# A change to a kernel

A Trainium2 kernel in raw Bass. Each change is traced through the code before it is run; then its result is given, and at the end why.

## The inputs

From the reference program:

~~~python
D_MODEL = 1024
BATCH = 1
SEQ = 256
DEPTH = 2
GRID_W = 64
CTX_LEN = 256
N_MIXERS = 2
N_ATTN_LAYERS = (DEPTH + 1) // 2
N_LRU_LAYERS = DEPTH // 2
HEAD_DIM = 64
N_HEADS = 16
N_KV_HEADS = 4
GROUP = N_HEADS // N_KV_HEADS
WINDOW = 128
ATTN_BLOCK = 128
ROPE_THETA = 10000.0
D_RNN = 1280
LRU_BLOCKS = 16
LRU_BLOCK_W = D_RNN // LRU_BLOCKS
CONV_W = 4
CONV_LEFT = 2
LRU_C = 8.0
N_EXPERTS = 64
TOP_K = 8
N_GROUPS = 8
TOPK_GROUPS = 4
D_EXPERT = 256
ROUTED_SCALE = 2.5
MOE_BLOCK = 128
RMS_EPS = 1e-6
kernel_name = 'hybrid_swa_sink_rglru_moe_dit'
~~~

The reference program's inputs, by name, type and shape:

~~~text
x: float32 [1, 256, 1024]
c: float32 [1, 1024]
ctx: float32 [1, 256, 1024]
c_ctx: float32 [1024]
ada_w: float32 [2, 1024, 6144]
ada_b: float32 [2, 6144]
norm1_g: float32 [2, 1024]
norm2_g: float32 [2, 1024]
attn_w_qkv: float32 [1, 1024, 1536]
attn_w_o: float32 [1, 1024, 1024]
attn_sink: float32 [1, 16]
lru_w_in: float32 [1, 1024, 2560]
lru_conv_w: float32 [1, 4, 1280]
lru_conv_b: float32 [1, 1280]
lru_wa: float32 [1, 2, 16, 80, 80]
lru_ba: float32 [1, 2, 1280]
lru_wx: float32 [1, 2, 16, 80, 80]
lru_bx: float32 [1, 2, 1280]
lru_lam: float32 [1, 2, 1280]
lru_w_out: float32 [1, 1280, 1024]
moe_router_w: float32 [2, 1024, 64]
moe_router_bias: float32 [2, 64]
moe_w_gate: float32 [2, 64, 1024, 256]
moe_w_up: float32 [2, 64, 1024, 256]
moe_w_down: float32 [2, 64, 256, 1024]
shared_w_gate: float32 [2, 1024, 256]
shared_w_up: float32 [2, 1024, 256]
shared_w_down: float32 [2, 256, 1024]
final_g: float32 [1024]
~~~

## The kernel

This version passes the check below. Parts that the changes do not touch are left out, as marked.

~~~python
import math
import concourse.bass as bass
from concourse import mybir
from contextlib import ExitStack
F32 = mybir.dt.float32
BF16 = mybir.dt.bfloat16
F32R = mybir.dt.float32r
I32 = mybir.dt.int32
U32 = mybir.dt.uint32
ALU = mybir.AluOpType
ACT = mybir.ActivationFunctionType
AX = mybir.AxisListType
P = 128
D = 1024
KD = D // P
# ... lines 16 to 18 left out
LAT_TILES = SEQ // P
TILES = TOK // P
# ... lines 21 to 23 left out
GRID_W = 64
# ... lines 25 to 29 left out
QD = HEADS * HD
# ... lines 31 to 41 left out
EXPERTS = 64
TOPK = 8
# ... lines 44 to 46 left out
FE = 256
KF = FE // P
# ... lines 49 to 51 left out
DEST, GAIN = 1, 2
# ... lines 53 to 57 left out
NBMAX = max_blocks(TILES) + 12
# ... lines 59 to 67 left out
class Chain:
    def __init__(self, eng, sem):
        self.eng, self.sem, self.n = eng, sem, 0
# ... lines 71 to 76 left out
class Core:
    def __init__(self, nc, stack, ins, table, out):
        self.nc, self.stack, self.ins, self.out = nc, stack, ins, out
        self.table_dram = table
        self.mod_rows = nc.dram_tensor("mod_rows", (2, 2, NMOD * D), F32, kind="Internal").ap()
        self.h2_rows = nc.dram_tensor("h2_rows", (TOK, D), F32, kind="Internal").ap()
        self.y_rows = nc.dram_tensor("y_rows", (TOK * TOPK, D), F32, kind="Internal").ap()
        self.mod_layer = 0
        self.sems = []
    def sem(self, name):
        self.sems.append(self.nc.alloc_semaphore(name=name))
        return self.sems[-1]
# ... lines 89 to 94 left out
    def mod_slots(self, first, n):
        return self.mods[:, first:first + n, :] if first < 8 else self.mods_rest[:, first - 8:first - 8 + n, :]
    def mod(self, t, m):
        return self.mod_slots(MOD_SLOT[self.mod_layer][t // LAT_TILES][m], 1)[:, 0, :]
    def mod_source(self, layer, stream, a, b):
        rows = self.mod_rows[layer, stream, a * D:b * D]
        return rows.partition_broadcast(P).rearrange("p (m d) -> p m d", d=D)
    def field(self, name, rows=P):
        a, b = FIELD[name]
        return self.table[0:rows, a:b]
# ... lines 105 to 116 stand in the diff
        part = self.groups[n][1]
        return {0: (slice(64, 128), "norm1_g", 2), 2: (slice(0, 64), "norm2_g", 0)}.get(part)
    def smalls(self):
        return sum(4 + (2 if self.scaled(n) else 0) for n in range(len(self.groups)))
    def load_small(self, q):
        ins = self.g.ins
        for n, (layer, part) in enumerate(self.groups):
            for j in range(self.TILES):
                c0 = part * self.W + j * 512
                q.dma_start(self.row[32 * j:32 * j + 32, n, :], ins["ada_b"][layer, c0:c0 + 512].partition_broadcast(32)).then_inc(self.small, 16)
            if self.scaled(n):
                _, name, first = self.scaled(n)
                for j in range(2):
                    rows = slice(32 * (first + j), 32 * (first + j) + 32)
                    q.dma_start(self.gains[rows, :], ins[name][layer, j * 512:j * 512 + 512].partition_broadcast(32)).then_inc(self.small, 16)
    def load(self, q, m):
        n, k = divmod(m, KD)
        layer, part = self.groups[n]
# ... lines 135 to 146 stand in the diff
        last.then_inc(self.used, 1)
    def finish(self, dve, n):
        dve.wait_ge(self.small, 16 * self.smalls())
        dve.wait_ge(self.used, KD * (n + 1))
        dve.tensor_tensor(self.row[:, n, :], self.g.ps[:, self.bank, :], self.row[:, n, :], ALU.add).then_inc(self.added, 1)
        dve.wait_ge(self.added, n + 1)
        if self.scaled(n):
            r = self.scaled(n)[0]
            dve.scalar_tensor_tensor(self.row[r, n, :], self.row[r, n, :], 1.0, self.gains[r, :], ALU.add, ALU.mult).then_inc(self.ready, 1)
        else:
            dve.sem_inc(self.ready, 1)
    def store(self, q, n):
        layer, part = self.groups[n]
        q.wait_ge(self.ready, n + 1)
        for s in range(2):
            for j in range(self.TILES):
                c0 = part * self.W + j * 512
                q.dma_start(self.g.mod_rows[layer, s:s + 1, c0:c0 + 512], self.row[32 * j + s:32 * j + s + 1, n, :]).then_inc(self.stored, 16)
    def wait_stored(self, q, n):
        q.wait_ge(self.stored, 16 * 2 * self.TILES * (n + 1))
def ada_phase(g):
    nc, ins = g.nc, g.ins
    with ExitStack() as st:
# ... lines 170 to 176 stand in the diff
        with nc.Block() as block:
            @block.sync
            def _(sp):
                sp.dma_start(craw[:, 0, :], ins["c"].rearrange("o (p k) -> p (o k)", k=KD)).then_inc(c_ready, 16)
# ... lines 181 to 194 left out
            def _(act):
                act.wait_ge(c_ready, 32)
                act.wait_ge(cs_clear, 1)
                for s in range(2):
                    act.activation(g.cs[:, :, s], craw[:, s, :], ACT.Silu).then_inc(c_silu, 1)
# ... lines 200 to 217 left out
                dve.tensor_copy(g.before_bf[:], g.field("before"))
# ... lines 219 to 224 left out
class NormRows:
    def __init__(self, g, tag, shift, gain):
        self.g, self.shift, self.gain = g, shift, gain
        self.squared, self.rooted = g.sem(tag + "_squared"), g.sem(tag + "_rooted")
        self.steps, self.ready = g.sem(tag + "_steps"), g.sem(tag + "_ready")
    def act(self, act, t):
# ... lines 231 to 233 left out
        act.activation(g.root[:, t:t + 1], g.sumsq[:, t:t + 1], ACT.Sqrt, bias=g.eps[:, 0:1], scale=1.0 / D).then_inc(self.rooted, 1)
    def dve(self, dve, t):
# ... lines 236 to 239 left out
        rows = dve.scalar_tensor_tensor(h, g.x[:, t, :], g.rstd[:, t:t + 1], self.gain(t), ALU.mult, ALU.mult)
        if self.shift is None:
            rows.then_inc(self.ready, 1)
            return
        rows.then_inc(self.steps, 1)
        dve.wait_ge(self.steps, 2 * t + 2)
        dve.tensor_tensor(h, h, self.shift(t), ALU.add).then_inc(self.ready, 1)
def qkv_phase(g, qT, kT, v):
# ... lines 248 to 252 left out
    with ExitStack() as st:
        sb = lambda n, s, d=F32: st.enter_context(nc.sbuf_tensor(n, s, d))
# ... lines 255 to 262 left out
        ada = AdaGroups(g, "ada1", [(0, 1), (0, 2)], 5, [wide(g.mods[:, 0:2, :]), wide(g.mods[:, 2:4, :]), wide(g.h[:, 2:4, :])],
                        g.h[:, 1, :].rearrange("p (n c) -> p n c", c=512), g.h[:, 0, 512:1024])
# ... lines 265 to 283 left out
        with nc.Block() as block:
            @block.sync
            def _(sp):
                src = ins["attn_w_qkv"][0].rearrange("(p k) n -> p k n", k=KD)
                for n, (c, k0, k1) in enumerate(parts):
# ... lines 289 to 291 left out
                    if c < NCH - 2:
                        half, a = divmod(c, 2)
                        for s in range(2):
                            c0 = half * HALF_Q + s * (HALF_Q // 2) + a * (CH // 2)
                            sp.dma_start(w[:, c % 2, k0:k1, s * (CH // 2):(s + 1) * (CH // 2)],
                                         src[:, k0:k1, c0:c0 + CH // 2]).then_inc(done, 16)
# ... lines 298 to 404 left out
            def _(pe):
# ... lines 406 to 435 left out
                for m, (kind, i) in enumerate(chunks):
                    if m >= 2:
                        pe.wait_ge(turned_a if m % 2 else turned_v, m // 2)
                    for t in range(TILES):
                        src = qk[:, t, (QD if kind == "k" else 0) + i * P:(QD if kind == "k" else 0) + (i + 1) * P]
                        last = pe.transpose(g.ps[:, 6 + m % 2, t * P:(t + 1) * P], src, g.ident)
                    last.then_inc(turned, 1)
def attention_phase(g, qT, kT, v, o):
# ... lines 444 to 449 left out
    with ExitStack() as st:
        sb = lambda n, s, d=F32: st.enter_context(nc.sbuf_tensor(n, s, d))
# ... lines 452 to 463 left out
        with nc.Block() as block:
# ... lines 465 to 546 left out
            def _(act):
                def copy(w):
# ... lines 549 to 552 left out
                    act.activation(probT[:, w % 2, k0:TOK], g.ps[:, T_BANK + w % 2, k0:TOK], ACT.Copy).then_inc(evac_a, 1)
# ... lines 554 to 572 left out
def project_phase(g, tag, w_dram, kp, nk, tiles, srcT=None, src=None, spare=None):
    rows = kp if srcT is None else srcT.shape[0]
    nc = g.nc
    with ExitStack() as st:
        sb = lambda n, s, d=F32: st.enter_context(nc.sbuf_tensor(n, s, d))
        w = sb(tag + "_w", [rows, nk, D])
        if srcT is None:
            srcT = sb(tag + "_srcT", [P, KD, tiles * P])
        gated = src[:, 0:2, :] if src is not None else sb(tag + "_gated", [P, 2, D])
        WG = 2
        late_mods = MOD_LOADS1[2:] if g.mod_layer else []
        mod_in = g.sem(tag + "_mod_in")
        w_ready = [g.sem(f"{tag}_w_ready{i}") for i in range(nk // WG)]
        turned, done, h_stored = g.sem(tag + "_turned"), g.sem(tag + "_done"), g.sem(tag + "_h_stored")
        hturned, hT_done = g.sem(tag + "_hturned"), g.sem(tag + "_hT_done")
        g.h_stored, g.h_stores = h_stored, tiles
# ... lines 589 to 595 stand in the diff
            bufs = [qs[:, 4 * m:4 * m + 4, :].rearrange("p m c -> p (m c)") for m in range(2)] + [ks[:].rearrange("p a b c -> p (a b c)")]
            ada = AdaGroups(g, "ada2", [(1, 0)], 2, bufs, vs[:, 0:2, :].rearrange("p a b -> p (a b)")[:, None, :],
                            vs[:, 2:4, :].rearrange("p a b -> p (a b)"))
        with nc.Block() as block:
            def pad(eng, first):
                for i in range(first, nk // WG, 2):
                    eng.memset(w[64:rows, WG * i:WG * (i + 1), :], 0.0).then_inc(padded[first], 1)
            @block.gpsimd
            def _(pool):
                if rows > kp:
# ... lines 606 to 613 left out
            def _(sp):
                for i in range(nk // WG):
                    if rows > kp:
                        sp.wait_ge(padded[i % 2], i // 2 + 1)
                    sp.dma_start(w[0:kp, WG * i:WG * (i + 1), :], w_dram[:, WG * i:WG * (i + 1), :]).then_inc(w_ready[i], 16)
# ... lines 619 to 659 left out
            def _(act):
                for dst, stream, r0, r1 in late_mods:
                    act.dma_start(g.mod_slots(dst, r1 - r0), g.mod_source(g.mod_layer, stream, r0, r1)).then_inc(mod_in, 16)
                if src is not None:
                    for t in range(tiles):
                        act.wait_ge(turned, t + 1)
                        act.activation(srcT[:, 0:KD // 2, t * P:(t + 1) * P],
                                       g.ps[:, 0, :].rearrange("p (k c) -> p k c", c=P), ACT.Copy).then_inc(turned_a, 1)
                def rows_turned(t):
                    act.wait_ge(hturned, t + 1)
                    for b in range(2):
                        act.activation(g.hT[:, 4 * b:4 * b + 4, t * P:(t + 1) * P],
                                       g.ps[:, b, :].rearrange("p (k c) -> p k c", c=P), ACT.Copy).then_inc(hT_done, 1)
# ... lines 673 to 705 left out
class Routes:
    def __init__(self, sb, layer, tiles):
        n = f"l{layer}_"
        self.slot = sb(n + "slot", [P, tiles, EXPERTS])
        self.entry = sb(n + "entry", [P, tiles, EXPERTS, 3 * PIECES], BF16)
        self.expert = sb(n + "expert", [1, NBMAX], I32)
        self.count = sb(n + "count", [1, 1], I32)
class ExpertWeights:
    def __init__(self, g, sb, layer):
        ins, tag = g.ins, f"m{layer}_"
        self.wgu = g.mods[:].rearrange("p m d -> p (m d)").rearrange("p (q a k f) -> p q a k f", q=2, a=2, f=FE)
        self.wd = sb(tag + "wd", [P, 2, KF, D])
        self.wgu_in = [g.sem(f"{tag}wgu_in{q}") for q in range(2)]
        self.wd_in = [g.sem(f"{tag}wd_in{q}") for q in range(2)]
        self.gate_up_w = [ins[n][layer].rearrange("e (p k) f -> e p k f", k=KD) for n in ("moe_w_gate", "moe_w_up")]
        self.down_w = ins["moe_w_down"][layer].rearrange("e (p j) d -> e p j d", j=KF)
# ... lines 722 to 730 left out
class PairWeights:
    def __init__(self, g, sb, layer):
        ins, tag = g.ins, f"m{layer}_"
        self.wgu = sb(tag + "wgu", [P, 2, 2, 2, KD, FE])
        self.wd = sb(tag + "wd", [P, 2, KF, D])
        self.gate_in, self.up_in = ([g.sem(f"{tag}{n}_in{q}") for q in range(2)] for n in ("gate", "up"))
        self.down_in = g.sem(f"{tag}down_in")
        self.gate_w, self.up_w = (ins[n][layer].rearrange("e (p k) f -> e p k f", k=KD) for n in ("moe_w_gate", "moe_w_up"))
        self.down_w = ins["moe_w_down"][layer].rearrange("e (p j) d -> e p j d", j=KF)
# ... lines 740 to 754 left out
def route_phase(g, layer, tiles, routes, weights):
    nc, ins = g.nc, g.ins
    tag = f"r{layer}"
    E, S = EXPERTS, slots_of(tiles)
    full = tiles * P // S
    with ExitStack() as st:
        sb = lambda n, s, d=F32: st.enter_context(nc.sbuf_tensor(f"{tag}_{n}", s, d))
        sem = lambda n: g.sem(f"{tag}_{n}")
# ... lines 763 to 765 left out
        wd = sb("wd", [P, KF, D])
        rbias = sb("rbias", [P, E])
        act_g = g.h[:, 0, :].rearrange("p (t f) -> p t f", f=FE)
        hid = g.h[:, 1, :].rearrange("p (t f) -> p t f", f=FE)
        hidT = sb("hidT", [P, 2, KF, P])
# ... lines 771 to 791 left out
        w_in, wgu_in, wd_in = sem("w_in"), sem("wgu_in"), sem("wd_in")
        routed, scored, gu_done, silued, hid_s = sem("routed"), sem("scored"), sem("gu_done"), sem("silued"), sem("hid_s")
        turned, hidT_s, y_done, gated_s = sem("hid_turned"), sem("hidT_s"), sem("y_done"), sem("gated_s")
        chain_s, masks, pos_done, nblk_s, ends = sem("chain"), sem("masks"), sem("pos_done"), sem("nblk_s"), sem("ends")
        covers_s, owners, blkstart_s, xadd = sem("covers_s"), sem("owners"), sem("blkstart_s"), sem("xadd")
        GU, POS, ROUTER = 2, 6, 7
        Y = (0, 2 if tiles == TILES else 4)
        ENDS, COUNT = (5 if tiles == TILES else 2), TILES * E
        with nc.Block() as block:
# ... lines 801 to 864 left out
            def _(act):
                act.wait_ge(routed, 1)
                act.activation(score[:], g.ps[:, ROUTER, 0:tiles * E].rearrange("p (t e) -> p t e", e=E), ACT.Sigmoid).then_inc(scored, 1)
                for t in range(tiles):
                    act.wait_ge(gu_done, t + 1)
                    act.activation(act_g[:, t, :], g.ps[:, GU + t, 0:FE], ACT.Silu).then_inc(silued, 1)
                for t in range(tiles):
                    act.wait_ge(turned, t + 1)
                    if t >= 2:
                        act.wait_ge(y_done, t - 1)
                    act.activation(hidT[:, t % 2, :, :], g.ps[:, ROUTER, 0:FE].rearrange("p (j c) -> p j c", c=P), ACT.Copy).then_inc(hidT_s, 1)
            @block.vector
            def _(dve):
                chain = Chain(dve, chain_s)
                def hidden(t):
                    dve.wait_ge(silued, t + 1)
                    dve.tensor_tensor(hid[:, t, :], act_g[:, t, :], g.ps[:, GU + t, FE:2 * FE], ALU.mult).then_inc(hid_s, 1)
                def shared_out(t):
                    dve.wait_ge(y_done, t + 1)
# ... lines 884 to 897 left out
                dve.wait_ge(w_in, 32)
# ... lines 899 to 971 left out
def expert_phase(g, layer, tiles, routes, weights):
    nc, ins = g.nc, g.ins
    tag = f"m{layer}"
    S = slots_of(tiles)
    last_token, last_row = tiles * P - 1, tiles * P * TOPK - 1
    with ExitStack() as st:
        sb = lambda n, s, d=F32: st.enter_context(nc.sbuf_tensor(f"{tag}_{n}", s, d))
        sem = lambda n: g.sem(f"{tag}_{n}")
        wgu, wd, wgu_in, wd_in = weights.wgu, weights.wd, weights.wgu_in, weights.wd_in
        xg = [g.h[0:S, q, :] for q in range(2)]
        CHUNKS = 4
        KC = KD // CHUNKS
        TURN_AT, SLOTS_AT, LATE = 1, 2, 3
        w_hi = sb("w_hi", [P, 2, 2, KD, FE], F32R)
        w_lo = sb("w_lo", [P, 2, 2, KD, FE], F32R)
        x_hi = sb("x_hi", [P, 2, KD, S], F32R)
        x_lo = sb("x_lo", [P, 2, KD, S], F32R)
        onehot = sb("onehot", [P, 2, tiles, S], BF16)
# ... lines 990 to 1005 stand in the diff
        def owner(eng, b):
            return eng.value_load(routes.expert[0:1, bass.ds(b, 1)], min_val=0, max_val=EXPERTS - 1)
        def after_wait(eng):
            eng.sem_inc(issue, 1)
        with nc.Block() as block:
            @block.sync
            def _(sp):
                def gate_up(i, q):
                    b = 2 * i + q
                    e = owner(sp, b)
                    sp.wait_ge(lo_s, CHUNKS * b - CHUNKS)
                    after_wait(sp)
                    weights.gate_up(sp, e, q)
                def down(i, q):
                    b = 2 * i + q
                    e = owner(sp, b)
                    sp.wait_ge(y_done, b - 1)
                    after_wait(sp)
                    weights.down(sp, e, q)
                final = last_pair(sp)
# ... lines 1026 to 1032 left out
                down(final, 0)
                down(final, 1)
            @block.gpsimd
            def _(pool):
                def gather(i, q):
                    b = 2 * i + q
                    pool.wait_ge(idx_s, b + 1)
                    if not (isinstance(i, int) and i == 0):
                        pool.wait_ge(xT_turned, b - 1)
                    after_wait(pool)
                    pool.indirect_dma_start(xg[q], None, g.h2_rows[0:tiles * P, :], bass.IndirectOffsetOnAxis(ap=gidx[q][:, 0:1], axis=0),
# ... lines 1044 to 1051 stand in the diff
                                            bounds_check=last_row, oob_is_err=False).then_inc(scattered[q], 16)
                for q in range(2):
                    pool.memset(xg[q], 0.0).then_inc(zeroed, 1)
                pool.wait_ge(zeroed, 2)
                final = last_pair(pool)
# ... lines 1057 to 1062 left out
                with pool.Fori(1, final + 1) as i:
# ... lines 1064 to 1068 left out
                for q in range(2):
                    pool.wait_ge(scattered[q], 16 * final + 16)
                    after_wait(pool)
                    pool.wait_ge(gathered[q], 16 * final + (32 if q else 48))
                    after_wait(pool)
            @block.tensor
            def _(pe):
                def slots(i, q):
# ... lines 1077 to 1081 left out
                    for t in range(tiles):
                        last = pe.matmul(g.ps[0:S, MB + q, 0:3 * PIECES], onehot[:, q, t, :],
                                         routes.entry[:, t, bass.ds(e, 1), :].rearrange("p o c -> p (o c)"),
                                         start=(t == 0), stop=(t == tiles - 1))
                    last.then_inc(meta_done, 1)
                def turn_tokens(i, q, first=False):
                    b = 2 * i + q
                    pe.wait_ge(gathered[q], 16 * (i + 1))
                    if not first:
                        pe.wait_ge(x_split, 2 * b)
                    after_wait(pe)
                    for k in range(KD):
                        last = pe.transpose(g.ps[:, XB + k // 4, (k % 4) * S:(k % 4 + 1) * S], xg[q][:, k::KD], g.ident[0:S, 0:S])
                    last.then_inc(xT_turned, 1)
# ... lines 1096 to 1111 stand in the diff
                    pe.wait_ge(x_split, 2 * b + 2)
                    if not first:
                        pe.wait_ge(hid_s, b)
                    for c in range(CHUNKS):
                        pe.wait_ge(lo_s, CHUNKS * b + (c + 1))
                        after_wait(pe)
                        for k in range(KC * c, KC * (c + 1)):
                            for n, (x, w) in enumerate(((x_hi, w_hi), (x_lo, w_hi), (x_hi, w_lo))):
                                last = pe.matmul(g.ps[0:S, GU, :].rearrange("p (a f) -> p a f", a=2), x[:, q, k, :],
                                                 w[:, q, :, k, :], start=(k == 0 and n == 0), stop=(k == KD - 1 and n == 2))
                        last.then_inc(chunk_used, 1)
                        if c == TURN_AT:
                            turn_tokens(i + q, 1 - q)
                        if c == SLOTS_AT:
                            slots(i + 1 + q, 1 - q)
                    if not first:
                        down(i - 1 + q, 1 - q, 0, first=(isinstance(i, int) and i == 0 and q == 1))
# ... lines 1129 to 1134 stand in the diff
                    last.then_inc(hid_turned, 1)
                    if not first:
# ... lines 1137 to 1144 stand in the diff
                with pe.Fori(1, final + 1) as i:
                    step(i, 0)
                    step(i, 1)
                for j in range(KF):
                    down(final, 1, j)
            @block.scalar
            def _(act):
                def tokens(i, q):
                    b = 2 * i + q
                    act.wait_ge(xT_turned, b + 1)
                    for n in range(2):
                        act.activation(x_hi[:, q, 4 * n:4 * n + 4, :], g.ps[:, XB + n, 0:4 * S].rearrange("p (k c) -> p k c", c=S), ACT.Copy).then_inc(x_high, 1)
                def split_high(i, q, chunks, first=False):
                    b = 2 * i + q
                    if 0 in chunks:
                        act.wait_ge(wgu_in[q], 32 * (i + 1))
                        if not first:
                            act.wait_ge(chunk_used, CHUNKS * b - CHUNKS)
# ... lines 1163 to 1174 stand in the diff
                    if split:
                        split_high(i + q, 1 - q, range(LATE), first=peeled and q == 0)
                    tokens(i + q, 1 - q)
# ... lines 1178 to 1194 stand in the diff
                step(1, 0, wait_y=False)
                step(1, 1)
                with act.Fori(2, final) as i:
                    step(i, 0)
# ... lines 1199 to 1205 stand in the diff
                    b = 2 * i + q
                    e = owner(dve, b)
                    if wait:
                        dve.wait_ge(meta_done, b - 1)
                    dve.scalar_tensor_tensor(onehot[:, q, :, :], routes.slot[:, :, bass.ds(e, 1)].to_broadcast([P, tiles, S]),
                                             g.table[:, bass.ds(b + FIELD[f"negbase{layer}"][0], 1)],
                                             g.field("iota")[:, None, 0:S].to_broadcast([P, tiles, S]),
                                             ALU.add, ALU.is_equal).then_inc(onehot_s, 1)
                def indices(i, q, wait=True):
                    b = 2 * i + q
                    dve.wait_ge(meta_done, b + 1)
                    if wait:
                        dve.wait_ge(gathered[q], 16 * i)
                    pieces = g.ps[0:S, MB + q, 0:3 * PIECES]
                    dve.tensor_reduce(meta[:, bass.ds(b, 1), :].rearrange("p o c -> p (o c)"), pieces.rearrange("p (c m) -> p c m", m=PIECES),
                                      AX.X, ALU.add).then_inc(meta_v, 1)
                    dve.wait_ge(meta_v, b + 1)
                    dve.tensor_scalar(gidx[q][:], meta[:, bass.ds(b, 1), 0], FAR, None, ALU.add).then_inc(idx_s, 1)
                def tokens(i, q):
                    b = 2 * i + q
                    dve.wait_ge(xT_turned, b + 1)
                    for n in range(2):
                        ks = slice(4 * n, 4 * n + 4)
                        dve.wait_ge(x_high, 2 * b + (n + 1))
                        dve.tensor_tensor(x_lo[:, q, ks, :], g.ps[:, XB + n, 0:4 * S].rearrange("p (k c) -> p k c", c=S),
                                          x_hi[:, q, ks, :].bitcast(F32), ALU.subtract).then_inc(x_split, 1)
                def split_low(i, q, chunks):
                    b = 2 * i + q
                    for c in chunks:
# ... lines 1235 to 1247 stand in the diff
                        split_low(i + q, 1 - q, range(LATE))
                    tokens(i + q, 1 - q)
                    indices(i + 1 + q, 1 - q)
                    first = isinstance(i, int) and i == 0 and q == 0
                    dve.wait_ge(silued, b + 1)
# ... lines 1253 to 1274 stand in the diff
                step(1, 0, first_y=True)
                step(1, 1)
                with dve.Fori(2, final) as i:
                    step(i, 0)
# ... lines 1279 to 1285 stand in the diff
    S = slots_of(tiles)
    last_token, last_row = tiles * P - 1, tiles * P * TOPK - 1
    half = (slice(0, S), slice(S, 2 * S))
    with ExitStack() as st:
        sb = lambda n, s, d=F32: st.enter_context(nc.sbuf_tensor(f"{tag}_{n}", s, d))
        sem = lambda n: g.sem(f"{tag}_{n}")
        wgu, wd = weights.wgu, weights.wd
        xg, ysb = g.h[:, 0, :], g.h[:, 2, :]
        xT = sb("xT", [P, KD, P])
        onehot = sb("onehot", [P, tiles, P], BF16)
        meta = sb("meta", [P, NBMAX // 2, 3])
        gidx = sb("gidx", [P, 1], U32)
        sidx = sb("sidx", [P, 1], U32)
        act_g = sb("act_g", [P, FE])
        hid = sb("hid", [P, FE])
        hidT = sb("hidT", [P, KF, P])
        gathered, scattered, zeroed, issue = sem("gathered"), sem("scattered"), sem("zeroed"), sem("issue")
        onehot_s, meta_done, meta_v, idx_s = sem("onehot_s"), sem("meta_done"), sem("meta_v"), sem("idx_s")
        xT_turned, xT_a, xT_v = sem("xT_turned"), sem("xT_a"), sem("xT_v")
        gate_done, up_done, silued, hid_s = sem("gate_done"), sem("up_done"), sem("silued"), sem("hid_s")
        hid_turned, hidT_s, y_done = sem("hid_turned"), sem("hidT_s"), sem("y_done")
        y_a, y_v, sidx_s = sem("y_a"), sem("y_v"), sem("sidx_s")
        GU, YB, XB, HB, MB = 0, 1, 3, 5, 6
# ... lines 1309 to 1316 left out
        with nc.Block() as block:
            @block.sync
            def _(sp):
                def gate_up(before, q):
# ... lines 1321 to 1323 left out
                    sp.sem_inc(issue, 1)
# ... lines 1325 to 1327 left out
                    sp.sem_inc(issue, 1)
                    for s in range(2):
                        weights.up(sp, experts[s], q, s)
                def down(i):
                    experts = [owner(sp, 2 * i + s) for s in range(2)]
                    sp.wait_ge(y_done, i)
                    sp.sem_inc(issue, 1)
# ... lines 1335 to 1346 left out
            def _(pool):
                def gather(i):
# ... lines 1349 to 1351 left out
                    pool.sem_inc(issue, 1)
                    pool.indirect_dma_start(xg, None, g.h2_rows[0:tiles * P, :], bass.IndirectOffsetOnAxis(ap=gidx[:, 0:1], axis=0),
                                            bounds_check=last_token, oob_is_err=False).then_inc(gathered, 16)
                def scatter(i):
                    pool.wait_ge(y_a, i + 1)
                    pool.wait_ge(y_v, i + 1)
                    pool.wait_ge(sidx_s, i + 1)
                    pool.sem_inc(issue, 1)
                    pool.indirect_dma_start(g.y_rows[0:tiles * P * TOPK, :], bass.IndirectOffsetOnAxis(ap=sidx[:, 0:1], axis=0), ysb, None,
                                            bounds_check=last_row, oob_is_err=False).then_inc(scattered, 16)
                pool.memset(xg, 0.0).then_inc(zeroed, 1)
                pool.wait_ge(zeroed, 1)
# ... lines 1364 to 1374 left out
                pool.sem_inc(issue, 1)
                pool.wait_ge(gathered, 32 * turns + 48)
                pool.sem_inc(issue, 1)
            @block.tensor
            def _(pe):
# ... lines 1380 to 1390 left out
                def turn_tokens(i):
                    pe.wait_ge(gathered, 16 * i + 16)
                    if not peeled(i):
                        pe.wait_ge(xT_a, i)
                        pe.wait_ge(xT_v, i)
                    pe.sem_inc(issue, 1)
                    for k in range(KD):
                        last = pe.transpose(g.ps[:, XB + k // 4, (k % 4) * P:(k % 4 + 1) * P], xg[:, k::KD], g.ident)
                    last.then_inc(xT_turned, 1)
                def project(q, r, a, loaded, done):
                    pe.wait_ge(loaded[q], 32 * r + 32)
                    pe.sem_inc(issue, 1)
# ... lines 1403 to 1442 left out
            def _(act):
                def tokens(i):
                    act.wait_ge(xT_turned, i + 1)
                    act.activation(xT[:, 0:4, :], g.ps[:, XB, :].rearrange("p (k c) -> p k c", c=P), ACT.Copy).then_inc(xT_a, 1)
# ... lines 1447 to 1465 left out
            def _(dve):
# ... lines 1467 to 1476 left out
                def indices(i):
                    dve.wait_ge(meta_done, i + 1)
                    if not peeled(i):
                        dve.wait_ge(gathered, 16 * i)
                    for s in range(2):
                        pieces = g.ps[half[s], MB, 9 * s:9 * s + 9]
                        dve.tensor_reduce(meta[half[s], bass.ds(i, 1), :].rearrange("p o c -> p (o c)"),
                                          pieces.rearrange("p (c m) -> p c m", m=PIECES), AX.X, ALU.add).then_inc(meta_v, 1)
                    dve.wait_ge(meta_v, 2 * i + 2)
                    last = dve.tensor_scalar(gidx[:], meta[:, bass.ds(i, 1), 0], FAR, None, ALU.add)
                    last.then_inc(idx_s, 1)
                def tokens(i):
                    dve.wait_ge(xT_turned, i + 1)
                    dve.tensor_copy(xT[:, 4:8, :], g.ps[:, XB + 1, :].rearrange("p (k c) -> p k c", c=P)).then_inc(xT_v, 1)
# ... lines 1491 to 1515 left out
def combine_phase(g, layer, tiles):
# ... lines 1517 to 1519 left out
    KH = TOPK // 2
    jobs = [(t, part) for t in range(tiles) for part in range(2)]
    with ExitStack() as st:
        sb = lambda n, s, d=F32: st.enter_context(nc.sbuf_tensor(f"{tag}_{n}", s, d))
        rows = sb("rows", [P, 4, KH, D])
# ... lines 1525 to 1528 left out
        src = g.y_rows[0:tiles * P * TOPK, :].rearrange("(t p k) d -> t p k d", p=P, k=TOPK)
# ... lines 1530 to 1592 left out
def lru_in_phase(g, par, uc, gate, hsum):
    nc, ins = g.nc, g.ins
    CH = 320
    CB_BLOCKS = CH // RW
# ... lines 1597 to 1599 left out
    with ExitStack() as st:
        sb = lambda n, s, d=F32: st.enter_context(nc.sbuf_tensor(n, s, d))
# ... lines 1602 to 1615 left out
        done, evac, turned, padded = g.sem("li_done"), g.sem("li_evac"), g.sem("li_turned"), g.sem("li_padded")
# ... lines 1617 to 1622 left out
        for n, (i, t) in enumerate(jobs):
            if 1 <= i <= U:
                per_job = CB_BLOCKS // (TILES if i < U else LAT_TILES)
                first = CB_BLOCKS * (i - 1) + per_job * t
# ... lines 1627 to 1630 left out
        with nc.Block() as block:
            @block.sync
            def _(sp):
                src = ins["lru_w_in"][0].rearrange("(p k) n -> p k n", k=KD)
# ... lines 1635 to 1763 left out
def lru_scan_phase(g, par, uc, gate, hsum):
# ... lines 1765 to 1768 left out
    groups = [range(sum(sizes[:i]), sum(sizes[:i + 1])) for i in range(len(sizes))]
    SLOTS = 2 * max(sizes)
    GB = 3
    with ExitStack() as st:
        sb = lambda n, s, d=F32: st.enter_context(nc.sbuf_tensor("ls_" + n, s, d))
        sem = lambda n: g.sem("ls_" + n)
# ... lines 1775 to 1786 left out
        w_in, wa_padded = [sem("w_in0"), sem("w_in1")], sem("wa_padded")
        w_done, zs, ln_s, chain_s = sem("w_done"), sem("zs"), sem("ln_s"), sem("chain")
        rates, halved, sig, bus, exps, sqs, omts, roots, scans = (sem(n) for n in ("rates", "halved", "sig", "bus", "exps", "sqs", "omts", "roots", "scans"))
        gturned, gated, acts, padded = sem("gturned"), sem("gated"), sem("acts"), sem("padded")
        lam = par[:, LAM * RB:(LAM + 2) * RB]
        arow, again = sb("ada_row", [P, 2, 512]), sb("ada_gains", [P, 512])
        bufs = [part.rearrange("p m d -> p (m d)") for part in (g.mods[:, 4:6, :], g.mods[:, 6:8, :], g.x[:, LAT_TILES:TILES, :])]
        ada = AdaGroups(g, "ada3", [(1, 1), (1, 2)], 7, bufs, arow, again)
# ... lines 1795 to 1938 left out
def backbone(nc, ins, table, out):
    with ExitStack() as stack:
        g = Core(nc, stack, ins, table, out)
        sb = lambda n, s, d=F32: stack.enter_context(nc.sbuf_tensor(n, s, d))
# ... lines 1943 to 1948 left out
        g.ps = stack.enter_context(nc.psum_tensor("ps", [P, 8, 512], F32))
# ... lines 1950 to 1955 left out
        with ExitStack() as layer:
            g.mods_rest = layer.enter_context(nc.sbuf_tensor("mods_rest", [P, 4, D], F32))
# ... lines 1958 to 2002 left out
def shape_table():
# ... lines 2004 to 2031 left out
    row = (tok // GRID_W).astype(f)[:, None] * inv
# ... lines 2033 to 2039 left out
def kernel(**inputs):
# ... lines 2041 to 2046 left out
    for name in _INS:
        a = _np.ascontiguousarray(inputs[name])
        arrays[f"in_{name}"] = a
        ins[name] = nc.dram_tensor(f"in_{name}", a.shape, _mybir.dt.from_np(a.dtype), kind="ExternalInput").ap()
    arrays["in_table"] = shape_table()
    table = nc.dram_tensor("in_table", arrays["in_table"].shape, F32, kind="ExternalInput").ap()
# ... lines 2053 to 2056 left out
~~~

## The check

Each version is built for the chip and then run in the instruction-level simulator with its race detector on. The run must end, and the outputs must be finite and agree with the reference within bounds. A version can fail by a data race, a semaphore race, a deadlock, NaN or inf, wrong values, a read of memory that it has not written, or a refusal by the build. The simulator fills memory that was never written with NaN and refuses most reads of bytes that still belong to an earlier tile. The race detector takes semaphore waits and drains, with what follows from them, as order. Queue order serves between TensorE's matmuls and transposes, except in the row-tile case below; on another engine it does not order a compute instruction's write after an earlier compute instruction's read, whatever the distance. It also counts as data races, when nothing orders them, two engines on one PSUM bank and 32-partition quadrant, reads included; two matmuls from different row tiles of one tiling mode into one bank and quadrant; and two Pool instructions in which different Q7 cores both read or both write the same 16 partitions, the cores being counted from each operand's start partition. A wait on an engine's compute instruction covers its earlier compute instructions. Most reads of SBUF or PSUM bytes last written under another tensor's name are refused, padding included.

## Change 1, to the kernel above

~~~diff
--- before.py
+++ after.py
@@ -105,12 +105,12 @@
 class AdaGroups:
     W = 2 * D
     TILES = 4
-    def __init__(self, g, tag, groups, bank, w, row, gains):
-        self.g, self.groups, self.bank, self.bufs = g, groups, bank, len(w)
+    def __init__(self, g, tag, groups, bank, w, row, gains, share=1):
+        self.g, self.groups, self.bank, self.bufs, self.share = g, groups, bank, len(w), share
         self.count = len(groups) * KD
         self.w, self.row, self.gains = w, row, gains
         bufs = self.bufs
-        self.w_in = [g.sem(f"{tag}_w_in{i}") for i in range(bufs)]
+        self.w_in = [g.sem(f"{tag}_w_in{i}") for i in range(bufs // share)]
         self.small, self.used, self.added = g.sem(tag + "_small"), g.sem(tag + "_used"), g.sem(tag + "_added")
         self.ready, self.stored = g.sem(tag + "_ready"), g.sem(tag + "_stored")
     def scaled(self, n):
@@ -135,12 +135,12 @@
         if m >= self.bufs:
             q.wait_ge(self.used, m - self.bufs + 1)
         src = self.g.ins["ada_w"][layer].rearrange("(p k) n -> p k n", k=KD)[:, k, part * self.W:(part + 1) * self.W]
-        q.dma_start(self.w[m % self.bufs], src).then_inc(self.w_in[m % self.bufs], 16)
+        q.dma_start(self.w[m % self.bufs], src).then_inc(self.w_in[m % self.bufs // self.share], 16)
     def project(self, pe, m):
         n, k = divmod(m, KD)
         if k == 0 and n:
             pe.wait_ge(self.added, n)
-        pe.wait_ge(self.w_in[m % self.bufs], 16 * (m // self.bufs + 1))
+        pe.wait_ge(self.w_in[m % self.bufs // self.share], 16 * self.share * (m // self.bufs + 1))
         for j in range(self.TILES):
             last = pe.matmul(self.g.ps[32 * j:32 * j + 32, self.bank, :], self.g.cs[:, k, :], self.w[m % self.bufs][:, j * 512:(j + 1) * 512],
                              start=(k == 0), stop=(k == KD - 1))
@@ -170,7 +170,7 @@
         sb = lambda n, s, d=F32: st.enter_context(nc.sbuf_tensor(n, s, d))
         craw = sb("ada_craw", [P, 2, KD])
         wbuf, arow, again = sb("ada0_w", [P, KD, 2 * D]), sb("ada0_row", [P, 1, 512]), sb("ada0_gains", [P, 512])
-        ada = AdaGroups(g, "ada0", [(0, 0)], 0, [wbuf[:, m, :] for m in range(KD)], arow, again)
+        ada = AdaGroups(g, "ada0", [(0, 0)], 0, [wbuf[:, m, :] for m in range(KD)], arow, again, share=2)
         c_ready, c_silu, cs_clear = g.sem("ada_c_ready"), g.sem("ada_c_silu"), g.sem("ada_cs_clear")
         mod_in, x_in, consts = g.sem("mod_in0"), g.sem("x_in"), g.sem("consts")
         norm = NormRows(g, "n1", lambda t: g.mod(t, SH1), lambda t: g.mod(t, SC1))
@@ -589,7 +589,7 @@
         norm = NormRows(g, tag + "_n2", lambda t: g.mod(t, SH2), lambda t: g.mod(t, SC2))
         turned_a, turned_v = g.sem(tag + "_turned_act"), g.sem(tag + "_turned_dve")
         gated_s, added = g.sem(tag + "_gated_s"), g.sem(tag + "_added")
-        padded = [g.sem(f"{tag}_padded{i}") for i in range(2)]
+        padded = [g.sem(f"{tag}_padded{i}") for i in range(2)] if rows > kp else []
         ada = None
         if spare:
             qs, ks, vs = spare
@@ -990,16 +990,18 @@
         meta = sb("meta", [S, NBMAX, 3])
         gidx = [sb(f"gidx{q}", [S, 1], U32) for q in range(2)]
         sidx = [sb(f"sidx{q}", [S, 1], U32) for q in range(2)]
-        act_g = sb("act_g", [S, FE])
-        hid = sb("hid", [S, FE])
-        hidT = sb("hidT", [P, 2, KF, S])
+        act_g, hid = g.mods_rest[0:S, 0, 0:FE], g.mods_rest[0:S, 0, FE:2 * FE]
+        hidT = g.mods_rest[:, 0, 2 * FE:2 * FE + 2 * S].rearrange("p (q c) -> p q c", q=2)
+        hidT_hi, hidT_lo = sb("hidT_hi", [P, 2, S], F32R), sb("hidT_lo", [P, 2, S], F32R)
+        wd_hi, wd_lo = sb("wd_hi", [P, D], F32R), sb("wd_lo", [P, D], F32R)
         ysb = [g.h[0:S, 2 + q, :] for q in range(2)]
         pair = lambda n: [sem(n + "0"), sem(n + "1")]
         gathered, scattered = pair("gathered"), pair("scattered")
         onehot_s, meta_done, idx_s, xT_turned, x_high, x_split = (sem(n) for n in ("onehot_s", "meta_done", "idx_s", "xT_turned", "x_high", "x_split"))
         silued, hid_s, hid_turned, hidT_s = (sem(n) for n in ("silued", "hid_s", "hid_turned", "hidT_s"))
-        y_done, y_a, y_v, sidx_s, zeroed, issue, meta_v = (sem(n) for n in ("y_done", "y_a", "y_v", "sidx_s", "zeroed", "issue", "meta_v"))
+        y_done, y_copied, sidx_s, zeroed, issue, meta_v = (sem(n) for n in ("y_done", "y_copied", "sidx_s", "zeroed", "issue", "meta_v"))
         hi_s, lo_s, chunk_used = (sem(n) for n in ("hi_s", "lo_s", "chunk_used"))
+        hidT_high, hidT_split, wd_hi_s, wd_lo_s, first_down = (sem(n) for n in ("hidT_high", "hidT_split", "wd_hi_s", "wd_lo_s", "first_down"))
         GU, YB, XB, HB, MB = 0, 1, 3, 5, 6
         def last_pair(eng):
             return (eng.value_load(routes.count[0:1, 0:1], min_val=EXPERTS - 3, max_val=max_blocks(tiles) - 3) >> 1) + 1
@@ -1044,8 +1046,7 @@
                                             bounds_check=last_token, oob_is_err=False).then_inc(gathered[q], 16)
                 def scatter(i, q):
                     b = 2 * i + q
-                    pool.wait_ge(y_a, b + 1)
-                    pool.wait_ge(y_v, b + 1)
+                    pool.wait_ge(y_copied, b + 1)
                     pool.wait_ge(sidx_s, b + 1)
                     after_wait(pool)
                     pool.indirect_dma_start(g.y_rows[0:tiles * P * TOPK, :], bass.IndirectOffsetOnAxis(ap=sidx[q][:, 0:1], axis=0), ysb[q], None,
@@ -1096,16 +1097,19 @@
                 def down(i, q, j, first=False):
                     b = 2 * i + q
                     if j == 0:
-                        pe.wait_ge(hidT_s, b + 1)
-                        pe.wait_ge(wd_in[q], 16 * (i + 1))
+                        pe.wait_ge(hidT_split, b + 1)
+                        pe.wait_ge(wd_lo_s, b + 1)
                         if not first:
-                            pe.wait_ge(y_a, b)
-                            pe.wait_ge(y_v, b)
+                            pe.wait_ge(y_copied, b)
+                        for m, (h, w) in enumerate(((hidT_hi, wd_hi), (hidT_hi, wd_lo), (hidT_lo, wd_hi))):
+                            for n in range(2):
+                                last = pe.matmul(g.ps[0:S, YB + n, :], h[:, q, :], w[:, n * 512:(n + 1) * 512], start=(m == 0), stop=False)
+                        last.then_inc(first_down, 1)
+                        return
+                    pe.wait_ge(hidT_s, b + 1)
                     for n in range(2):
-                        last = pe.matmul(g.ps[0:S, YB + n, :], hidT[:, q, j, :], wd[:, q, j, n * 512:(n + 1) * 512],
-                                         start=(j == 0), stop=(j == KF - 1))
-                    if j == KF - 1:
-                        last.then_inc(y_done, 1)
+                        last = pe.matmul(g.ps[0:S, YB + n, :], hidT[:, q, :], wd[:, q, j, n * 512:(n + 1) * 512], start=False, stop=True)
+                    last.then_inc(y_done, 1)
                 def step(i, q):
                     b = 2 * i + q
                     first = isinstance(i, int) and i == 0 and q == 0
@@ -1129,6 +1133,7 @@
                     pe.wait_ge(hid_s, b + 1)
                     if not first:
                         pe.wait_ge(hidT_s, b)
+                        pe.wait_ge(hidT_split, b)
                     after_wait(pe)
                     for j in range(KF):
                         last = pe.transpose(g.ps[:, HB, j * S:(j + 1) * S], hid[:, j::KF], g.ident[0:S, 0:S])
@@ -1137,8 +1142,8 @@
                         down(i - 1 + q, 1 - q, 1)
                 slots(0, 0)
                 slots(0, 1)
+                turn_tokens(0, 0, first=True)
                 slots(1, 0)
-                turn_tokens(0, 0, first=True)
                 final = last_pair(pe)
                 step(0, 0)
                 step(0, 1)
@@ -1163,12 +1168,18 @@
                     for c in chunks:
                         k = slice(KC * c, KC * (c + 1))
                         act.activation(w_hi[:, q, :, k, :], wgu[:, q, :, k, :], ACT.Copy).then_inc(hi_s, 1)
-                def y_half(i, q, wait=True):
+                def down_high(i, q):
+                    b = 2 * i + q
+                    act.wait_ge(wd_in[q], 16 * (i + 1))
+                    if not (isinstance(i, int) and i == 0 and q == 0):
+                        act.wait_ge(first_down, b)
+                    act.activation(wd_hi[:], wd[:, q, 0, :], ACT.Copy).then_inc(wd_hi_s, 1)
+                def copy_y(i, q, wait=True):
                     b = 2 * i + q
                     act.wait_ge(y_done, b + 1)
                     if wait:
                         act.wait_ge(scattered[q], 16 * i)
-                    act.activation(ysb[q][:, 0:512], g.ps[0:S, YB, :], ACT.Copy).then_inc(y_a, 1)
+                    act.activation(ysb[q], g.ps[0:S, YB:YB + 2, :].rearrange("p a b -> p (a b)"), ACT.Copy).then_inc(y_copied, 1)
                 def step(i, q, wait_y=True, split=True):
                     b = 2 * i + q
                     peeled = isinstance(i, int) and i == 0
@@ -1178,17 +1189,20 @@
                     act.wait_ge(chunk_used, CHUNKS * (b + 1))
                     if not (peeled and q == 0):
                         act.wait_ge(hid_s, b)
-                    act.activation(act_g[:], g.ps[0:S, GU, 0:FE], ACT.Silu).then_inc(silued, 1)
+                    act.activation(act_g, g.ps[0:S, GU, 0:FE], ACT.Silu).then_inc(silued, 1)
                     if split:
                         split_high(i + q, 1 - q, range(LATE, CHUNKS))
                     act.wait_ge(hid_turned, b + 1)
                     if not peeled:
                         act.wait_ge(y_done, b - 1)
-                    act.activation(hidT[:, q, :, :], g.ps[:, HB, 0:KF * S].rearrange("p (j c) -> p j c", c=S), ACT.Copy).then_inc(hidT_s, 1)
+                    act.activation(hidT[:, q, :], g.ps[:, HB, S:2 * S], ACT.Copy).then_inc(hidT_s, 1)
+                    act.activation(hidT_hi[:, q, :], g.ps[:, HB, 0:S], ACT.Copy).then_inc(hidT_high, 1)
+                    down_high(i, q)
                     if not (peeled and q == 0):
-                        y_half(i - 1 + q, 1 - q, wait=wait_y)
-                split_high(0, 0, range(CHUNKS), first=True)
+                        copy_y(i - 1 + q, 1 - q, wait=wait_y)
+                split_high(0, 0, range(LATE), first=True)
                 tokens(0, 0)
+                split_high(0, 0, range(LATE, CHUNKS), first=True)
                 final = last_pair(act)
                 step(0, 0)
                 step(0, 1, wait_y=False)
@@ -1199,7 +1213,7 @@
                     step(i, 1)
                 step(final, 0)
                 step(final, 1, split=False)
-                y_half(final, 1)
+                copy_y(final, 1)
             @block.vector
             def _(dve):
                 def pick(i, q, wait=True):
@@ -1235,13 +1249,17 @@
                         k = slice(KC * c, KC * (c + 1))
                         dve.wait_ge(hi_s, CHUNKS * b + (c + 1))
                         dve.tensor_tensor(w_lo[:, q, :, k, :], wgu[:, q, :, k, :], w_hi[:, q, :, k, :].bitcast(F32), ALU.subtract).then_inc(lo_s, 1)
-                def y_half(i, q, wait=True):
+                def row_index(i, q, wait=True):
                     b = 2 * i + q
                     if wait:
                         dve.wait_ge(scattered[q], 16 * i)
                     dve.tensor_scalar(sidx[q][:], meta[:, bass.ds(b, 1), DEST], FAR, None, ALU.add).then_inc(sidx_s, 1)
-                    dve.wait_ge(y_done, b + 1)
-                    dve.tensor_copy(ysb[q][:, 512:D], g.ps[0:S, YB + 1, :]).then_inc(y_v, 1)
+                def down_low(i, q):
+                    b = 2 * i + q
+                    dve.wait_ge(hidT_high, b + 1)
+                    dve.tensor_tensor(hidT_lo[:, q, :], g.ps[:, HB, 0:S], hidT_hi[:, q, :].bitcast(F32), ALU.subtract).then_inc(hidT_split, 1)
+                    dve.wait_ge(wd_hi_s, b + 1)
+                    dve.tensor_tensor(wd_lo[:], wd[:, q, 0, :], wd_hi[:].bitcast(F32), ALU.subtract).then_inc(wd_lo_s, 1)
                 def step(i, q, first_y=False, split=True):
                     b = 2 * i + q
                     if split:
@@ -1253,22 +1271,24 @@
                     dve.wait_ge(meta_v, b + 1)
                     if not first:
                         dve.wait_ge(hid_turned, b)
-                    dve.scalar_tensor_tensor(hid[:], act_g[:], meta[:, bass.ds(b, 1), GAIN], g.ps[0:S, GU, FE:2 * FE],
+                    dve.scalar_tensor_tensor(hid, act_g, meta[:, bass.ds(b, 1), GAIN], g.ps[0:S, GU, FE:2 * FE],
                                              ALU.mult, ALU.mult).then_inc(hid_s, 1)
                     if split:
                         split_low(i + q, 1 - q, range(LATE, CHUNKS))
                     if not first:
-                        y_half(i - 1 + q, 1 - q, wait=not first_y)
+                        row_index(i - 1 + q, 1 - q, wait=not first_y)
                     pick(i + 2, q)
+                    down_low(i, q)
                 pick(0, 0, wait=False)
+                indices(0, 0, wait=False)
                 pick(0, 1, wait=False)
-                indices(0, 0, wait=False)
                 indices(0, 1, wait=False)
+                split_low(0, 0, range(LATE))
+                tokens(0, 0)
+                split_low(0, 0, range(LATE, CHUNKS))
                 pick(1, 0)
                 indices(1, 0)
                 pick(1, 1)
-                split_low(0, 0, range(CHUNKS))
-                tokens(0, 0)
                 final = last_pair(dve)
                 step(0, 0)
                 step(0, 1, first_y=True)
@@ -1279,7 +1299,7 @@
                     step(i, 1)
                 step(final, 0)
                 step(final, 1, split=False)
-                y_half(final, 1)
+                row_index(final, 1)
 def expert_pair_phase(g, layer, tiles, routes, weights):
     nc = g.nc
     tag = f"m{layer}"
~~~

### Trace

1. Hunks in order.
- AdaGroups: `share` groups w_in semaphores; ada0 uses share=2, so 8 buffers use 4 semaphores.
- project_phase: `padded` becomes empty unless `rows > kp`.
- expert_phase allocations: act_g, hid and hidT become views of `g.mods_rest[:, 0]`; hidT_hi/lo and wd_hi/lo (F32R) are new; y_copied replaces y_a and y_v; five semaphores are added.
- Pool: scatter waits on y_copied.
- PE: `down` j=0 becomes three F32R products into YB and YB+1, j=1 stays fp32; one wait is added before the HB transposes; prelude reordered.
- ACT: down_high and copy_y of two banks; prelude reordered.
- DVE: row_index and down_low; prelude reordered.

2. Can a shared w_in pass early? ada0 has one group, m = 0..7, bufs = 8. Loads 0 and 1 each add 16 to w_in[0]. `project(0)` waits for 16*2*1 = 32, the total of both, so neither transfer's partial completions can satisfy it. m=7 uses w_in[3] at 32. There is no second trip. Other users have share=1, which gives the old index and value. The 32 closes it.

3. Can `padded[...]` be indexed when empty? SP and Pool use it under `if rows > kp`. The remaining caller of pad is not printed. With rows == kp its memset would hit weight rows with no wait by SP, so an unguarded call does not fit the passing kernel.

4. Shapes. FE = 256, so act_g is columns 0:256, hid 256:512 and hidT 512:512+2S, inside 1024 for S up to 128. The three are disjoint. `hid[:, j::KF]` gives [S,128]. HB columns 0:S hold j=0 and feed hidT_hi/lo; S:2S hold j=1 and feed hidT. `wd[:, q, 0, :]` is split, and j=1 uses `wd[:, q, j]`. The factors pair correctly.

5. Does the view in mods_rest destroy a live modulation row? Slot 8 is overwritten. MOD_SLOT and the combine lines are left out. ExpertWeights already overlays slots 0-7, so rows needed by combine must sit in 8-11. A gate for two streams needs two of those four. Which two is not printed, so no fault follows from visible lines, but this stays the main uncertainty. Every access uses the one name mods_rest, and act_g, hid and hidT are each written before being read, so the stale-name rule is not met.

6. Space and semaphores. SBUF drops 2048+16S bytes and gains 16S+8192, net +6144 B per partition; the total cannot be formed from the printed lines. Semaphores: expert +4, ada0 -4, padded -2 for each project_phase with rows == kp. The count does not grow.

7. Operand rules. hidT_lo takes one PSUM input and one SBUF input, which suits VectorE. wd_lo has two SBUF inputs, both starting at partition 0, the same quadrant. F32R outputs from ACT and DVE with a bitcast read match x_hi/x_lo. YB matmuls are 512 fp32 columns, one bank each. copy_y reads banks 1 and 2 in one ACT instruction; the Trainium skill's advanced-details page allows a multi-bank read.

8. The accumulation in YB. m=0 has start=True for n=0 and n=1, in different banks. m=1 and m=2 add, then j=1 adds with start=False. Between them PE writes only HB, bank 5, so no `first_mm` clears YB bits; the Trainium skill's PSUM page limits clearing to the output's bank. Dropping lo*lo leaves a tiny error, and j=1 is full fp32.

9. HB bank order. ACT copies S:2S, then 0:S with hidT_high. DVE waits `hidT_high >= b+1`, which covers both ACT reads, then reads HB and raises hidT_split. PE's next transposes wait hidT_s and hidT_split at b. No two engines meet in bank 5.

10. wd_hi, single buffer. At b=0 ACT skips first_down; PE waits `wd_lo_s >= 1`. At b=1 ACT waits `first_down >= 1`, raised by down(0) after its six matmuls. PE had waited wd_lo_s, so DVE's read of wd_hi is covered too. For wd_lo, DVE at b waits `wd_hi_s >= b+1`, which follows ACT's `first_down >= b`, so PE's old reads are finished. At b=7 the values are 7 and 8, and the same chain holds.

11. hidT_hi[q] and hidT_lo[q] are reused at b+2. ACT waits `y_done >= b-1` from b=2 (1 at b=2), meaning down(b-2) is complete. DVE inherits this through hidT_high. At b=0,1 the slots are fresh.

12. Does PE's j=1 read wd without a wd_in wait? The old wait moved to ACT: wd_in[q], then wd_hi_s, then wd_lo_s, then PE. DVE's read of wd follows the same path. SP's overwrite waits `y_done >= b-1`, behind all three readers.

13. Removed waits. PE waits `y_copied >= b` in place of y_a and y_v, and ACT's copy covers both banks. Block 0 is `first`; block 1 needs 1. DVE no longer waits y_done; sidx is still guarded by `scattered[q] >= 16*i`. DVE writes to x_lo are ordered by xT_turned and to w_lo through hi_s and ACT's chunk_used, so neither leaned on y_done.

14. Can the steps deadlock? ACT at step b needs first_down b. PE issues down(b-1,0) before the transposes that raise hid_turned b+1, on which ACT waits earlier, so it is already met. down(b-1,0) needs down_low(b-1) at the end of DVE step b-1, which needs only ACT step b-1; and `y_copied >= b-1`, from copy_y(b-2) at the end of ACT step b-1, whose y_done b-1 comes from PE step b-1. These go backwards.

15. wd_in is now needed one step earlier. SP's loop body is left out; the tail `down(final, 0)` and `down(final, 1)` suggests gate_up(i) before down(i-1). Even if both gate_up(i) loads come first, gate_up(i,1) needs lo_s of block 2i-1, made in DVE step 2i-2 before down_low. ACT makes its high parts there before waiting hid_turned. So SP reaches down(i-1,0) before ACT must have it. down(i-1,1) needs `y_done >= 2i-2`, from PE step 2i-2. No cycle appears.

16. Preludes. DVE: pick 0, indices 0, pick 1, indices 1, split_low chunks 0-2, tokens, chunk 3, pick 2, indices 2, pick 3. PE: slots 0, slots 1, turn_tokens, slots 2. ACT: high 0-2, tokens, high 3. indices 0 needs slots 0. The gather needs idx_s 1, and turn_tokens needs the gather. DVE tokens need xT_turned 1. slots 2 is issued after the turn and needs pick 2, which is after tokens. indices 2 needs slots 2. The order is acyclic. MB is rewritten by slots 2 only after pick 2, which follows indices 0 on DVE; its wait lines are left out but fit the `onehot_s` counter.

17. Scatter and ysb. copy_y(0) and copy_y(1) skip the wait; copy_y at b=2 waits `scattered[0] >= 16`. That scatter needs y_copied 1 and sidx_s 1, both made in step 1. The last copy_y and row_index serve block 2*final+1.

18. Weighing: no printed line gives a fault. The riskiest new access is the single wd_hi buffer, closed by `act.wait_ge(first_down, b)` with PE's wd_lo_s wait. What remains is the unseen use of slot 8, which would give wrong values, and 6144 more bytes of SBUF. The forecast is a pass.

Verdict before the run: it passes the check (chance of passing: 77 in 100).

### Result

The version passed the check. It also gave the right result on a Trainium2 chip.

## Why change 1 passed

A near version failed with a data race:

~~~text
PsumBankConflict: PSUM bank conflict (core 0): DVE READ(ps) and the earlier Activation READ(ps) both use PSUM bank 5, partitions 0-31, and nothing orders them: the earlier instruction is Activation instruction #195 and engine DVE is only synchronized with Activation instructions through #194.
Prior Instruction I-4550 : ACT Activation out=[dt.float32@mods_rest_set+512:[[4096, 128], [1, 128]]] in=[dt.float32@ps_set+2688:[[4096, 128], [1, 128]], 0, 1, 0] func=ActivationFunctionType.Copy  update:S[m0_hidT_s]++1
[cut]
~~~

From that version to this one:

~~~diff
--- before.py
+++ after.py
@@ -1196,6 +1196,6 @@
                     if not peeled:
                         act.wait_ge(y_done, b - 1)
+                    act.activation(hidT[:, q, :], g.ps[:, HB, S:2 * S], ACT.Copy).then_inc(hidT_s, 1)
                     act.activation(hidT_hi[:, q, :], g.ps[:, HB, 0:S], ACT.Copy).then_inc(hidT_high, 1)
-                    act.activation(hidT[:, q, :], g.ps[:, HB, S:2 * S], ACT.Copy).then_inc(hidT_s, 1)
                     down_high(i, q)
                     if not (peeled and q == 0):
~~~

The easiest place to break is PSUM bank 5 (`HB`), which ACT reads twice and DVE reads once per block. ACT first issues `act.activation(hidT[:, q, :], g.ps[:, HB, S:2 * S], ACT.Copy)`, then the `hidT_hi` copy with `.then_inc(hidT_high, 1)`. DVE waits `dve.wait_ge(hidT_high, b + 1)` before it reads `g.ps[:, HB, 0:S]`.

The deciding rules are the check's: a wait on a compute instruction covers that engine's earlier compute ones, and two engines in one bank and quadrant conflict when nothing orders them, reads included. The Trainium skill's PSUM page has the second rule too, for different columns as well.

The near version has the two copies swapped. Its message names the prior read at `ps_set+2688`: 5 × 512 + 128, so bank 5, columns from S = 128, updating `m0_hidT_s`. That is the `hidT` copy, #195. DVE was synchronized only through #194, likely the `hidT_hi` copy; the DVE read is likely the `hidT_lo` subtraction. Here the `hidT` copy comes first, so the same wait covers both.

PE's next transposes into the bank are held by `pe.wait_ge(hidT_s, b)` and `pe.wait_ge(hidT_split, b)`. The skill page measures ScalarE-read with VectorE-read as `PSUM_COLLISION`; no chip run of the near version is shown.

The trace in hindsight. The forecast was right. Step 9 decided it: it took the ACT order, the `hidT_high` wait and the bank together, exactly the spot of the near version's fault.

Step 18 named `wd_hi` the riskiest access; its closing lines hold too. Recounted: net 8192 - 2048 = 6144 bytes, six matmuls for block 0, `first_down` at 7 and `wd_lo_s` at 8 for block 7.

Steps 3, 5, 6, 15 and 16 leaned on left-out lines: the other `pad` call, `MOD_SLOT`, how often phases are called, SP's loop, and the `onehot_s` wait in `slots`. The pass settles, for this input, that slot 8 is free, the space suffices and the order ends.

To carry over. When a change makes a second engine read a PSUM bank and quadrant that another engine reads in several instructions, check that the wait covers the last of those reads, whatever columns each one takes.
